# A change to a kernel

A Trainium2 kernel in raw Bass. Each change is traced through the code before it is run; then its result is given, and at the end why.

## The inputs

From the reference program:

~~~python
D_MODEL = 1024
BATCH = 1
SEQ = 512
DEPTH = 1
EPS = 1e-6
A_GROUPS = 8
A_GROUP_DIM = D_MODEL // A_GROUPS
A_WIDTH = A_GROUPS * A_GROUP_DIM
CHUNK = 128
B_HEADS = 8
B_HEAD_DIM = D_MODEL // 16
B_V_DIM = 2 * B_HEAD_DIM
QK_WIDTH = B_HEADS * 2 * B_HEAD_DIM
B_WIDTH = B_HEADS * B_V_DIM
Q_BLOCK = 128
IN_COLS = 2 * A_WIDTH + 2 * QK_WIDTH + B_WIDTH
N_GROUPS = 4
EXPERTS_PER_GROUP = 8
N_EXPERTS = N_GROUPS * EXPERTS_PER_GROUP
TOP_K = 2
D_EXPERT = D_MODEL // 4
MOE_BLOCK = 128
MEM_LEN = 256
HEAD_DIM = 64
NSA_HEADS = 8
NSA_GROUPS = 2
NSA_HPG = NSA_HEADS // NSA_GROUPS
NSA_WIDTH = NSA_HEADS * HEAD_DIM
KV_WIDTH = NSA_GROUPS * HEAD_DIM
CMP_BLOCK = 32
CMP_STRIDE = 16
CMP_HIDDEN = 256
SLC_BLOCK = 64
SLC_TOPK = 16
WINDOW = 512
NSA_Q_BLOCK = 64
FORCE = 1e6
CONV_WIDTH = 512
CONV_KSIZE = 31
MEM_HEADS = 4
MEM_HEAD_DIM = 128
MEM_WIDTH = MEM_HEADS * MEM_HEAD_DIM
N_BRANCH = 3
D_FF = -(-8 * D_MODEL // (3 * 256)) * 256
RMS_EPS = 1e-6
LN_EPS = 1e-5
def setup_inputs(seed=0):
    out = dict(first_inputs(seed))
    for name, value in second_inputs(seed + 1).items():
        if name != "x":
            out[name + "_2"] = value
    return out
def setup_inputs(seed=0):
    import zlib
    import numpy as np
    out = dict(_drawn_inputs(seed))
    spreads = {}
    factors = {'v_norm_g': 3.743,
     'b_s': 2.961,
     'q_norm_g': 4.238,
     'k_norm_g': 2.86,
     'lambda_k1': 5.195,
     'lambda_q2': 5.584,
     'sub_norm_g': 3.944,
     'b_gate': 3.786,
     'b_rg': 5.837,
     'b_re': 4.757,
     'norm_mix_2': 8.0,
     'nsa_qk_norm_2': 8.0,
     'cmp_pos_2': 46.296,
     'conv_b_2': 47.61,
     'conv_ln_g_2': 40.009,
     'conv_ln_b_2': 198.599,
     'norm_mem_2': 8.0,
     'mem_qk_norm_2': 8.0,
     'norm_ffn_2': 14.405}
    for name, (base, spread) in spreads.items():
        noise = np.random.default_rng([zlib.crc32(name.encode()), seed]).standard_normal(out[name].shape)
        drawn = base * np.exp(spread * noise) if base else spread * noise
        out[name] = __import__('jax').numpy.asarray(drawn.astype(out[name].dtype))
    for name, factor in factors.items():
        out[name] = (out[name] * factor).astype(out[name].dtype)
    return out
~~~

## The kernel

This version passes the check below. Parts that the changes do not touch are left out, as marked.

~~~python
from contextlib import ExitStack
import numpy as np
import concourse.bass as bass
from concourse import mybir
ALU = mybir.AluOpType
ACT = mybir.ActivationFunctionType
F32 = mybir.dt.float32
AX = mybir.AxisListType.X
P = 128
D = 1024
T = 512
KD = D // P
NT = T // P
HEADS1 = 8
EXPERTS, GROUPS, EPG, DFE = 32, 4, 8, 256
FE = DFE // P
MEM = 256
NCMP = T // 16 - 1
CMPF = 2
LP = 16
CONVT = 4
TAPS = 31
# ... lines 23 to 27 left out
BIG = 1e30
CH = 1024
R = 6
RS = 4
R32 = mybir.dt.float32r
# ... lines 33 to 40 left out
C0 = {}
NCHUNK = 0
for _name, _n in COUNTS:
# ... lines 44 to 59 stand in the diff
for _name, _n in SMALL:
    S0[_name] = (NSMALL, NSMALL + _n)
# ... lines 62 to 75 left out
def block_program(nc, xT, memT, stream, small, rows, outT, cT_dram, x_dram):
    with ExitStack() as ctx:
        def sb(name, shape):
            return ctx.enter_context(nc.sbuf_tensor(name, shape, F32))
        def sem(name):
            return ctx.enter_context(nc.semaphore(name))
        psum = ctx.enter_context(nc.psum_tensor("psum", [P, 8, 512], F32))
        area_at = -(-nc.sbuf_base // 32) * 32
        area = sb("area", [P, 60, 512])
        area_r = [nc.alloc_sbuf_tensor_at(f"area_r{i}", [P, 2, 512], R32, offset=area_at + 4096 * i) for i in range(30)]
        def tr(i):
            return area_r[i // 2][:, i % 2, :]
        ring = sb("ring", [P, R, CH])
# ... lines 89 to 105 stand in the diff
        den = sb("den", [P, 16])
        negm = sb("negm", [P, 16])
# ... lines 108 to 117 left out
        loads = [sem(f"ring{i}") for i in range(R)]
        weights_used = sem("weights_used")
        w_hi, w_lo = sem("w_hi"), sem("w_lo")
        x_in, params_in, mem_in = sem("x_in"), sem("params_in"), sem("mem_in")
        consts = sem("consts")
        dve_self = sem("dve_self")
        def tile(i, n=512):
            return area[:, i, 0:n]
        def flat(i, n):
            return area[:, i:i + -(-n // 512), :].rearrange("p a b -> p (a b)")[:, 0:n]
        def par(name, i=0, n=1):
            return sml[:, S0[name][0] + i:S0[name][0] + i + n]
        X0, HH1, HL1, U, K, VB, Q, SCR, PT = 40, 0, 8, 16, 24, 32, 40, 48, 56
        YAH, YAL, YBH, YBL = 48, 16, 24, 32
        GATE1, MERGED1, MGH, MGL = 40, [44, 45, 46, 47, 56, 57, 58, 59], 24, 32
        X = 0
# ... lines 134 to 140 stand in the diff
            return nc.alloc_sbuf_tensor_at(name, shape, R32, offset=area_at + 2048 * first)
# ... lines 142 to 151 left out
        before = row[:, 256:384]
# ... lines 153 to 156 left out
            st["norm" + part] = sem(f"norm_{part}")
# ... lines 158 to 163 left out
        S = lambda name: st[name]
        NB = {"n1": 0, "n2": 1, "nx": 2, "nm": 3, "nf": 4}
        for name in ("va_sq", "va_ss", "va_root", "va_out", "u_out", "z_mm", "z_out", "vb_out", "lam_e", "lam_ok",
                     "g1_act", "g1_out", "x1_out", "lg_mm", "rt_max", "rt_exp", "rt_out", "ctt", "ct_out",
                     "ct_dram_ok", "cb_in", "fb_silu", "fb_c", "fb_hid", "fb_y", "fb_add", "mrg1", "mrg2",
                     "pos_mm", "consts2", "flag_ok", "moe_done", "ht_mm", "ht_hi", "ht_lo", "ht_zero",
# ... lines 170 to 176 stand in the diff
            return [(C0["qk"] + j, (HH1, HL1), T, Q + j if j < 8 else K + j - 8,
                     par("qg") if j < 8 else kgs[:, 0:1], ones64, 1.0 / 64) for j in range(16)]
# ... lines 179 to 182 left out
        def q2_entries():
            return ([(C0["q2"] + j, (HH, HL), T, Q2 + j, kgs[:, 1:2], ones64, 1.0 / 64) for j in range(4)]
                    + [(C0["q2"] + 4 + j, (HH, HL), T, QM + j, kgs[:, 2:3], ones, 1.0 / P) for j in range(4)])
        km_tiles = area[:, KM:KM + 2, :].rearrange("p a (b n) -> p (a b) n", n=MEM)
        mem_tiles = area[:, MEMT:MEMT + 4, :].rearrange("p a (b n) -> p (a b) n", n=MEM)
# ... lines 188 to 191 left out
        x2 = area[:, X2:X2 + 2, :].rearrange("p a (g n) -> p a g n", g=2)
# ... lines 193 to 200 stand in the diff
                return lambda k: (mem_part(MEMH, k), mem_part(MEML, k))
# ... lines 202 to 223 left out
        TURNED = {"diff": (1,), "nsa": ("s", "w", "c"), "mem": (0,)}
        PRE = {"diff": "d", "nsa": "n", "mem": "m"}
# ... lines 226 to 230 left out
        def _(sp):
# ... lines 232 to 236 left out
            def segment(lo, hi, freed, less):
                turns = (hi - lo) // R
                with sp.Fori(0, turns) as t:
                    for s in range(R):
                        sp.wait_ge(freed, t * R + (lo + s - less))
                        load(t * R + (lo + s), (lo + s) % R)
                for c in range(lo + turns * R, hi):
                    sp.wait_ge(freed, c - less)
                    load(c, c % R)
            for c in range(R):
# ... lines 247 to 253 stand in the diff
            def link(ins):
                steps[0] += 1
# ... lines 256 to 261 stand in the diff
            link(nc.gpsimd.memset(ones64[0:64, 0:64], 1.0))
            link(nc.gpsimd.memset(ones64[64:128, 64:128], 1.0))
# ... lines 264 to 276 stand in the diff
            link(nc.gpsimd.memset(cmp01[:], 1.0))
            link(nc.gpsimd.affine_select(out=cmp01[:], in_=cmp01[:], compare_op=ALU.is_ge, fill=0.0, base=-31,
                                    pattern=[[P, NT], [-16, NCMP]], channel_multiplier=1))
# ... lines 280 to 283 left out
            def split(lo, hi):
                turns = (hi - lo) // 12
                with pool.Fori(0, turns) as t:
                    for j in range(12):
                        low(t * 12 + (split_no(lo) + j + 1), lo + j)
                for c in range(lo + 12 * turns, hi):
                    low(split_no(c) + 1, c)
            def low(count, c):
# ... lines 292 to 298 stand in the diff
            pool.wait_ge(S("consts2"), 1)
# ... lines 300 to 305 left out
            with pool.If(crowded == 1):
# ... lines 307 to 309 left out
                with pool.Fori(0, GROUPS) as g:
                    pool.wait_ge(S("fb_hid"), g * (EPG * FE) + 1)
# ... lines 312 to 318 stand in the diff
                pe.wait_ge(w_lo, split_no(c) + 1)
            def mm(out, lhsT, rhs, first, last):
                return nc.tensor.matmul(out, lhsT, rhs, start=first, stop=last)
            def mm3(out, lhsT, rhs, first, last):
                mm(out, lhsT[0], rhs[0], first, False)
                mm(out, lhsT[0], rhs[1], False, False)
                return mm(out, lhsT[1], rhs[0], False, last)
            def parts(c, lo, hi):
                return ring_hi[:, c % RS, lo:hi], ring_lo[:, c % RS, lo:hi]
# ... lines 328 to 350 left out
            def normed(name, entries, lag=2):
                n_e = len(entries)
                for j in range(n_e + lag):
                    if j < n_e:
                        c, base, n, _, _, _, _ = entries[j]
                        if j >= 4:
                            pe.wait_ge(S(name + "out"), j - 3)
                        by_tile(c, j % 4, rhs_of(base), n)
                    if j >= lag:
                        jj = j - lag
                        n, mat = entries[jj][2], entries[jj][5]
                        pe.wait_ge(S(name + "sq"), jj + 1)
                        if jj >= 2:
                            pe.wait_ge(S(name + "root"), jj - 1)
                        mm(psum[:, 4 + jj % 2, 0:n], mat[:], area[:, (SCR if name == "qk" else SCR2) + jj % 2, 0:n],
                           True, True).then_inc(
                            S(name + "sum"), 1)
            def attention(kind):
                units, maps = score_items(kind)
                a, nm, nt = PRE[kind], len(maps), len(TURNED[kind])
                for u in range(len(units) + 3):
                    if u < len(units):
                        h, i = units[u]
                        for mi, m in enumerate(maps):
# ... lines 375 to 385 stand in the diff
# ... lines 386 to 412 left out
            def waited(hi, lo, ready, base, do):
                def of(k):
                    if do:
                        pe.wait_ge(ready, base + k + 1)
                    return tr(hi + k), tr(lo + k)
# ... lines 418 to 424 stand in the diff
                    pe.wait_ge(S("va_out"), 4)
                token_major(C0["va"] + 4 * hf, 0, tokens(HH1, HL1), NT,
                            lambda k: pe.wait_ge(S("normout"), KD * NB["n1"] + k + 1))
            for j in range(8):
# ... lines 429 to 435 stand in the diff
# ... lines 436 to 447 left out
# ... lines 448 to 453 stand in the diff
                for j in range(4):
# ... lines 455 to 470 stand in the diff
# ... lines 471 to 623 left out
            norm_sum("nx", lambda k: tile(SCR2 + k))
# ... lines 625 to 648 left out
            for c in range(CONVT):
                if c >= 2:
                    pe.wait_ge(S("conv_u"), c - 1)
                for w in range(2):
# ... lines 653 to 669 stand in the diff
# ... lines 670 to 695 left out
            attention("nsa")
# ... lines 697 to 703 stand in the diff
            for c in range(CONVT):
                pe.wait_ge(S("ln_sq"), c + 1)
# ... lines 706 to 754 left out
        def _(act):
            def A(out, in_, f, bias=0.0, scale=1.0, accum=None):
                if accum is not None:
                    return nc.scalar.activation(out, in_, f, bias=bias, scale=scale, accum_out=accum)
                return nc.scalar.activation(out, in_, f, bias=bias, scale=scale)
            used = [0]
            def high(c):
                act.wait_ge(loads[c % R], 16 * (c // R + 1))
                A(ring_hi[:, c % RS, :], ring[:, c % R, :], ACT.Copy).then_inc(w_hi, 1)
            def follow(n):
# ... lines 765 to 778 stand in the diff
            def normed(name, entries, lag=1):
                for j in range(len(entries) + lag):
                    if j < len(entries):
                        c, _, n, _, _, _, _ = entries[j]
                        follow(c + 1)
                        if j >= 2:
                            act.wait_ge(S(name + "sum"), j - 1)
                        A(tile((SCR if name == "qk" else SCR2) + j % 2, n), psum[:, j % 4, 0:n], ACT.Square).then_inc(S(name + "sq"), 1)
                    if j >= lag:
                        jj = j - lag
                        n, inv = entries[jj][2], entries[jj][6]
                        act.wait_ge(S(name + "sum"), jj + 1)
                        if jj >= 2:
                            act.wait_ge(S(name + "out"), jj - 1)
                        A(root[:, jj % 2, 0:n], psum[:, 4 + jj % 2, 0:n], ACT.Sqrt, bias=eps[:, 0:1],
                          scale=inv).then_inc(S(name + "root"), 1)
            def attention(kind):
# ... lines 796 to 798 left out
                for u in range(len(units) + 3):
                    if u < len(units):
                        h, i = units[u]
                        for mi, m in enumerate(maps):
# ... lines 803 to 812 stand in the diff
                                        den[:, t % 16:t % 16 + 1])
                            ins.then_inc(S(a + "e"), 1)
                    if 2 <= u < len(units) + 2:
                        h, i = units[u - 2]
                        for ri, m in enumerate(TURNED[kind]):
# ... lines 818 to 823 left out
                            A(area[0:w, PTS[kind] + r % 4, 0:P * nb], psum[0:w, 4 + r % 2, 0:P * nb], ACT.Copy).then_inc(
                                S(a + "pt"), 1)
# ... lines 826 to 839 stand in the diff
# ... lines 840 to 849 left out
            for hf in range(2):
                follow(C0["vb"] + 4 * hf + 4)
                for t in range(NT):
                    A(vb[:, t, 512 * hf:512 * hf + 512], psum[:, 4 + t, :], ACT.Copy).then_inc(S("vb_out"), 1)
            normed("qk", qk_entries())
# ... lines 855 to 874 stand in the diff
# ... lines 875 to 909 left out
                    def high(p):
                        act.wait_ge(weights_used, g * CPG + (C0["moe"] + GC["w", p] + 4))
                        A(yt_hi[:, p, :].rearrange("p (a b) -> p a b", a=2),
                          psum[:, 4 + 2 * (p % 2):6 + 2 * (p % 2), :], ACT.Copy).then_inc(S("sp_yh"), 1)
# ... lines 914 to 929 left out
# ... lines 930 to 943 stand in the diff
# ... lines 944 to 960 left out
                A(tile(SCR2 + c % 2), psum[:, 5 + 2 * (c % 2), :], ACT.Sigmoid).then_inc(S("conv_sig"), 1)
# ... lines 962 to 975 left out
            norm("nm", lambda k: mem_tiles[:, k, :], lambda k: mem_sq[:, k, :], MEM,
                 ready=lambda k: act.wait_ge(mem_in, 16 * KD) if k == 0 else None, bank=0)
# ... lines 978 to 989 left out
                A(tile(SCR2 + c), tile(CV + c), ACT.Square).then_inc(S("ln_sq"), 1)
# ... lines 991 to 1021 left out
        def _(dve):
# ... lines 1023 to 1027 left out
            def link(ins):
                mark(ins)
                dve.wait_ge(dve_self, steps[0])
            def split(hi, lo, raw):
                link(V.tensor_copy(hi, raw))
                return V.tensor_tensor(lo, raw, hi.bitcast(F32), ALU.subtract)
            def norm(name, src, raw, hi, lo, gain, n=T):
                dve.wait_ge(S("normroot"), NB[name] + 1)
                link(V.reciprocal(root[:, 0, 0:n], root[:, 0, 0:n]))
                for k in range(KD):
                    ins = V.scalar_tensor_tensor(out=raw(k), in0=src(k), scalar=par(gain, k), in1=root[:, 0, 0:n],
                                                 op0=ALU.mult, op1=ALU.mult)
                    if hi is not None:
                        link(ins)
                        ins = split(hi(k), lo(k), raw(k))
                    ins.then_inc(S("normout"), 1)
            def normed(name, entries, dst, between=None):
                for j, (c, _, n, to, gain, _, _) in enumerate(entries):
                    dve.wait_ge(S(name + "root"), j + 1)
                    r = root[:, j % 2, 0:n]
                    link(V.reciprocal(r, r))
                    V.scalar_tensor_tensor(out=dst(j, to), in0=psum[:, j % 4, 0:n], scalar=gain, in1=r,
                                           op0=ALU.mult, op1=ALU.mult).then_inc(S(name + "out"), 1)
                    if between is not None:
# ... lines 1052 to 1064 stand in the diff
            def attention(kind, between=None):
                units, maps = score_items(kind)
                a, nm, nt = PRE[kind], len(maps), len(TURNED[kind])
                for u in range(len(units) + 1):
                    if u < len(units):
                        h, i = units[u]
                        for mi, m in enumerate(maps):
                            t = u * nm + mi
                            n = att_map(kind, h, i, m)[2]
# ... lines 1074 to 1089 stand in the diff
                                src = s
                            V.tensor_reduce(neg, src, AX, ALU.max, negate=True).then_inc(S(a + "nm"), 1)
                    if u >= 1:
                        h, i = units[u - 1]
                        for mi, m in enumerate(maps):
# ... lines 1095 to 1113 left out
                            else:
                                V.tensor_scalar(p, p, d, None, ALU.mult).then_inc(S(a + "p"), 1)
                    if between is not None:
# ... lines 1117 to 1123 stand in the diff
            V.tensor_scalar(kgs[:, 3:4], par("subg"), 1.0 - LAM_INIT, None, ALU.mult).then_inc(S("lam_ok"), 1)
            lam = row[:, ROWS["lam"][0]:ROWS["lam"][1]].rearrange("p (a b n) -> p a b n", a=2, b=2)
# ... lines 1126 to 1133 stand in the diff
                    dve.wait_ge(S("va_sq"), 4 * hf + t + 1)
# ... lines 1135 to 1153 left out
            dve.wait_ge(S("lam_e"), 2)
# ... lines 1155 to 1171 stand in the diff
                    dve.wait_ge(S("g1_act"), 2 * m + j + 1)
                    dve.wait_ge(weights_used, C0["merge1"] + 4 * m + 3 + j)
# ... lines 1174 to 1187 left out
            def first_hot(out, src, mx, w, order):
                link(V.tensor_tensor(out, src, bc(mx, w), ALU.is_equal))
# ... lines 1190 to 1196 stand in the diff
            gl, el = L[:, :, 0:GROUPS], L[:, :, GROUPS:36]
# ... lines 1198 to 1329 left out
            norm("nx", lambda k: tile(X + k), lambda k: tile(SCR2 + k), lambda k: tr(HH + k), lambda k: tr(HL + k),
                 "normmix")
            normed("kv", kv_entries(), lambda j, to: tile(to))
# ... lines 1333 to 1335 left out
            for kv in range(2):
                dve.wait_ge(S("kv_x2"), 4 * kv + 4)
                for g in range(2):
                    src = x2[:, kv, g, :].rearrange("p (n l) -> p l n", l=8)
                    for lh in range(2):
# ... lines 1341 to 1354 stand in the diff
                s = slice(NCMP * g, NCMP * g + NCMP)
                V.scalar_tensor_tensor(out=kc[64 * g:64 * g + 64, 0:NCMP], in0=psum[0:64, 4, s],
                                       scalar=par("nsag", 1)[0:64, :], in1=root[0:64, 0, s],
                                       op0=ALU.mult, op1=ALU.mult).then_inc(S("cmp_out"), 1)
# ... lines 1359 to 1366 stand in the diff
                V.scalar_tensor_tensor(out=tile(CV + c), in0=psum[:, 6, :], scalar=-1.0 / (CONVT * P), in1=tile(CV + c),
                                       op0=ALU.mult, op1=ALU.add).then_inc(S("ln_d"), 1)
# ... lines 1369 to 1374 left out
                V.tensor_tensor(tile(CV + c), tile(CV + c), root[:, 0, :], ALU.mult).then_inc(S("ln_n"), 1)
# ... lines 1376 to 1418 left out
def cols(v):
    return v.reshape(-1, P).T
def layout(a):
    g = lambda n: np.asarray(a[n])[0]
    w_in, w2in = g("w_in"), g("w_in_2")
    wg, ua, ub = tiles_by_m(g("w_gate")), tiles_by_m(g("w_up_a")), tiles_by_m(g("w_up_b"))
    order = [0, 4, 1, 5, 2, 6, 3, 7]
    wq = w2in[:, 0:512].reshape(D, 8, 64)[:, order].reshape(D, 512)
    kv = w2in[:, 512:1280]
# ... lines 1428 to 1434 left out
    parts = [token_major(w_in[:, 1024:2048], 512, 2), tiles_by_m(w_in[:, 0:1024]),
             token_major(w_in[:, 4096:5120], 512, 2), tiles_by_m(w_in[:, 2048:4096]),
             np.stack([wg[:8], wg[8:], ua, ub], 1).reshape(32, P, CH), tiles_by_m(g("w_out"))]
# ... lines 1438 to 1452 left out
    parts += [tiles_by_m(g("w_out_2")), ff[:2 * FH], down[:FH], ff[2 * FH:], down[FH:]]
# ... lines 1454 to 1465 stand in the diff
        g("cmp_pos_2").reshape(2, LP, P).transpose(2, 0, 1).reshape(P, -1)], 1)
# ... lines 1467 to 1482 left out
~~~

## The check

Each version is built for the chip and then run in the instruction-level simulator with its race detector on. The run must end, and the outputs must be finite and agree with the reference within bounds. A version can fail by a data race, a semaphore race, a deadlock, NaN or inf, wrong values, a read of memory that it has not written, or a refusal by the build. The simulator fills memory that was never written with NaN and refuses most reads of bytes that still belong to an earlier tile. The race detector takes semaphore waits and drains, with what follows from them, as order. Queue order serves between TensorE's matmuls and transposes, except in the row-tile case below; on another engine it does not order a compute instruction's write after an earlier compute instruction's read, whatever the distance. It also counts as data races, when nothing orders them, two engines on one PSUM bank and 32-partition quadrant, reads included; two matmuls from different row tiles of one tiling mode into one bank and quadrant; and two Pool instructions in which different Q7 cores both read or both write the same 16 partitions, the cores being counted from each operand's start partition. A wait on an engine's compute instruction covers its earlier compute instructions. Most reads of SBUF or PSUM bytes last written under another tensor's name are refused, padding included.

## Change 1, to the kernel above

~~~diff
--- before.py
+++ after.py
@@ -44,16 +44,17 @@
     C0[_name] = NCHUNK
     NCHUNK += _n
 MOE0, MOE1 = C0["moe"], C0["moe"] + EXPERTS * CPE
+CMP0, CMP1 = C0["cmp"], C0["cmp"] + 8
 def split_no(c):
-    return c if c < MOE0 else c - (MOE1 - MOE0)
+    return c if c < MOE0 else c - (MOE1 - MOE0) - (CMP1 - CMP0 if c >= CMP1 else 0)
 GC = {}
 _c = 0
 for _k, _p in SEQ:
     GC[_k, _p] = _c
     _c += 8 if _k == "h" else 4
-SMALL = [("norm1", 8), ("gv", 8), ("qg", 1), ("kg", 1), ("subg", 1), ("bgate", 16), ("norm2", 8),
+SMALL = [("ws", 8 * P), ("norm1", 8), ("gv", 8), ("qg", 1), ("kg", 1), ("subg", 1), ("bgate", 16), ("norm2", 8),
          ("normmix", 8), ("nsag", 4), ("convw", CONVT * TAPS), ("convb", 4), ("lng", 4), ("lnb", 4),
-         ("normmem", 8), ("memg", 2), ("normffn", 8), ("ws", 8 * P), ("wr", 8 * 36), ("wg", 8 * 24),
+         ("normmem", 8), ("memg", 2), ("normffn", 8), ("wr", 8 * 36), ("wg", 8 * 24),
          ("cw2", 4 * 64), ("pos", 2 * LP)]
 S0 = {}
 NSMALL = 0
@@ -89,17 +90,20 @@
         high_at = -(-nc.sbuf_base // 32) * 32
         ring_hi = ctx.enter_context(nc.sbuf_tensor("ring_hi", [P, RS, CH], R32))
         ring_lo = ctx.enter_context(nc.sbuf_tensor("ring_lo", [P, RS, CH], R32))
+        small_at = -(-nc.sbuf_base // 32) * 32
         sml = sb("sml", [P, NSMALL])
+        slopes = nc.alloc_sbuf_tensor_at("slopes", [P, HEADS1, P], R32, offset=small_at + 4 * S0["ws"][0])
         row = sb("row", [P, NROWS])
         ones = sb("ones", [P, P])
         ones64 = sb("ones64", [P, P])
         ident = sb("ident", [P, P])
-        dist = sb("dist", [P, 512])
-        diagneg = sb("diagneg", [P, P])
+        dist = ctx.enter_context(nc.sbuf_tensor("dist", [P, 512], R32))
+        diagbig = ctx.enter_context(nc.sbuf_tensor("diagbig", [P, P], R32))
         cmpneg = sb("cmpneg", [P, NT, NCMP])
         cmp01 = sb("cmp01", [P, NT, NCMP])
         root = sb("root", [P, 2, 512])
         eps = sb("eps", [P, 2])
+        pick = sb("pick", [P, 15])
         kgs = sb("kgs", [P, 4])
         lamt = sb("lamt", [P, 8])
         lamp = sb("lamp", [P, 2, 64])
@@ -134,7 +138,7 @@
         VA = K
         HF, HG, CBT = 48, 8, 16
         HH, HL, Q2, QM, KSW, KM, VM, VSW, UP, CV, ON, OM = 8, 16, 24, 28, 32, 34, 36, 38, 40, 4, 0, 40
-        SCR2, PT2, KVC, X2, XP, XPH, XPL, MEMT, MEMH, MEML = 45, 53, 57, 55, 0, 4, 28, 24, 28, 4
+        SCR2, PT2, KVC, X2, XP, MEMT, MEMH, MEML = 45, 53, 57, 55, 0, 24, 28, 0
         ONH, ONL, CVH, CVL, OMH, OML, GATE2 = 24, 28, 32, 36, 45, 49, 53
         X3, FFH, FFL, AH, AL, SIL, RAW = 8, 16, 0, 24, 35, 46, 50
         def rounded(name, first, shape):
@@ -170,7 +174,7 @@
                      "sp_sel", "sp_t", "sp_selT", "sp_c", "sp_cs", "sp_g", "sp_ga", "sp_gd", "sp_silu", "sp_hid",
                      "sp_T", "sp_hT", "sp_yh", "sp_yl", "sp_s", "sp_x", "vm_out",
                      "vsw_out", "gn_mm", "gn_act", "kv_raw", "kv_x2", "kv_xp", "cmp_gelu", "cmp_mm", "cmp_out", "cmp_root",
-                     "conv_sig", "conv_out", "conv_u", "ln_sum", "ln_d", "ln_sq", "ln_root", "ln_n", "ln_out",
+                     "conv_sig", "conv_out", "conv_pool", "on_rec", "on_bc", "on_norm", "ya_split", "conv_u", "ln_sum", "ln_d", "ln_sq", "ln_root", "ln_n", "ln_out",
                      "g2_act", "g2_out", "x3_out", "ff_silu", "ff_out", "fin", "xf_out", "br_split", "x_spilled", "g2_on", "stored"):
             st[name] = sem(name)
         def qk_entries():
@@ -193,8 +197,6 @@
         NW = LP * 2 * NCMP
         xp_raw = [flat(XP + 2 * kv, NW) for kv in range(2)]
         xp = [w.rearrange("p (l g n) -> p l g n", l=LP, g=2) for w in xp_raw]
-        def window_part(base, kv):
-            return area_r[base // 2 + kv][:].rearrange("p a b -> p (a b)")[:, 0:NW]
         upad = flat(UP, CONVT * (T + TAPS - 1)).rearrange("p (c n) -> p c n", c=CONVT)
         def rhs_of(pair):
             if pair is None:
@@ -247,7 +249,9 @@
                 load(c, c)
             segment(R, MOE0 + R, w_lo, R - 1)
             segment(MOE0 + R, MOE1 + R, weights_used, R - 1)
-            segment(MOE1 + R, NCHUNK, w_lo, R - 1 + MOE1 - MOE0)
+            segment(MOE1 + R, CMP0 + R, w_lo, R - 1 + MOE1 - MOE0)
+            segment(CMP0 + R, CMP1 + R, weights_used, R - 1)
+            segment(CMP1 + R, NCHUNK, w_lo, R - 1 + MOE1 - MOE0 + CMP1 - CMP0)
         @block.gpsimd
         def _(pool):
             steps = [0]
@@ -256,6 +260,8 @@
                 ins.then_inc(consts, 1)
                 pool.wait_ge(consts, steps[0])
             link(nc.gpsimd.memset(ones[:], 1.0))
+            link(nc.gpsimd.memset(pick[:], 0.0))
+            link(nc.gpsimd.memset(pick[:, 7:8], 1.0))
             link(nc.gpsimd.memset(eps[:, 0:1], EPS))
             link(nc.gpsimd.memset(eps[:, 1:2], LN_EPS))
             link(nc.gpsimd.memset(ones64[:], 0.0))
@@ -264,13 +270,16 @@
             link(nc.gpsimd.memset(ident[:], 0.0))
             link(nc.gpsimd.affine_select(out=ident[:], in_=ident[:], compare_op=ALU.not_equal, fill=1.0, base=0,
                                     pattern=[[-1, P]], channel_multiplier=1))
-            link(nc.gpsimd.iota(dist[:], pattern=[[-1, 512]], base=384, channel_multiplier=1,
+            far, diag = tile(PT), tile(PT + 1, P)
+            link(nc.gpsimd.iota(far, pattern=[[-1, 512]], base=384, channel_multiplier=1,
                                 allow_small_or_imprecise_dtypes=True))
-            link(nc.gpsimd.affine_select(out=dist[:], in_=dist[:], compare_op=ALU.is_ge, fill=BIG, base=384,
-                                    pattern=[[-1, 512]], channel_multiplier=1))
-            link(nc.gpsimd.memset(diagneg[:], 0.0))
-            link(nc.gpsimd.affine_select(out=diagneg[:], in_=diagneg[:], compare_op=ALU.is_ge, fill=-BIG, base=0,
-                                    pattern=[[-1, P]], channel_multiplier=1))
+            link(nc.gpsimd.affine_select(out=far, in_=far, compare_op=ALU.is_ge, fill=BIG, base=384,
+                                         pattern=[[-1, 512]], channel_multiplier=1))
+            link(nc.gpsimd.tensor_copy(dist[:], far))
+            link(nc.gpsimd.memset(diag, 0.0))
+            link(nc.gpsimd.affine_select(out=diag, in_=diag, compare_op=ALU.is_ge, fill=BIG, base=0,
+                                         pattern=[[-1, P]], channel_multiplier=1))
+            link(nc.gpsimd.tensor_copy(diagbig[:], diag))
             link(nc.gpsimd.memset(cmpneg[:], 0.0))
             link(nc.gpsimd.affine_select(out=cmpneg[:], in_=cmpneg[:], compare_op=ALU.is_ge, fill=-BIG, base=-31,
                                     pattern=[[P, NT], [-16, NCMP]], channel_multiplier=1))
@@ -292,7 +301,22 @@
                 pool.wait_ge(w_hi, count)
                 nc.gpsimd.tensor_tensor(ring_lo[:, c % RS, :], ring[:, c % R, :], ring_hi[:, c % RS, :].bitcast(F32),
                                         ALU.subtract).then_inc(w_lo, 1)
-            split(0, MOE0)
+            split(0, C0["vb"] + RS)
+            pool.wait_ge(S("z_mm"), 8)
+            for h in range(HEADS1):
+                link(nc.gpsimd.tensor_scalar(slopes[:, h, :], ident[:], -2.0 ** (-(h + 1)), None, ALU.mult))
+            split(C0["vb"] + RS, C0["merge1"] + RS)
+            pool.wait_ge(S("do"), 4 * HEADS1)
+            heads = area[0:8, PT + 2:PT + 4, :].rearrange("p a (b n) -> p (a b) n", n=P)
+            link(nc.gpsimd.memset(heads, 0.0))
+            nc.gpsimd.affine_select(out=heads, in_=heads, compare_op=ALU.not_equal, fill=1.0, base=0,
+                                    pattern=[[-1, HEADS1], [0, P]], channel_multiplier=1).then_inc(S("on_rec"), 1)
+            pool.wait_ge(S("dt"), 4 * HEADS1)
+            for k in range(KD):
+                link(nc.gpsimd.tensor_copy(tr(YAH + k), tile(U + k)))
+                nc.gpsimd.tensor_tensor(tr(YAL + k), tile(U + k), tr(YAH + k).bitcast(F32), ALU.subtract).then_inc(
+                    S("ya_split"), 1)
+            split(C0["merge1"] + RS, MOE0)
             pool.wait_ge(S("z_out"), 8)
             nc.gpsimd.iota(slot, pattern=[[1, SLOTS]], base=0, channel_multiplier=0,
                            allow_small_or_imprecise_dtypes=True).then_inc(S("consts2"), 1)
@@ -312,7 +336,22 @@
                     for e in range(EPG):
                         pool.dma_start(tile(CBT + e), cT_dram[bass.ds(g * EPG + e, 1), :].partition_broadcast(
                             P).rearrange("p a n -> p (a n)")).then_inc(S("cb_in"), 16)
-            split(MOE1, NCHUNK)
+            split(MOE1, CMP0)
+            split(CMP1, C0["merge2"] + RS)
+            pool.wait_ge(S("conv_u"), CONVT)
+            for s in range(2 * TAPS):
+                tap, c = divmod(s, 2)
+                c += 2
+                src, w = upad[:, c, tap:tap + T], par("convw", c * TAPS + tap)
+                if tap == 0:
+                    ins = nc.gpsimd.tensor_scalar(tile(CV + c), src, w, par("convb", c), ALU.mult, ALU.add)
+                else:
+                    term = tile(KVC + s % 2)
+                    pool.wait_ge(S("conv_pool"), s - 1)
+                    link(nc.gpsimd.tensor_scalar(term, src, w, None, ALU.mult))
+                    ins = nc.gpsimd.tensor_tensor(tile(CV + c), tile(CV + c), term, ALU.add)
+                ins.then_inc(S("conv_pool"), 1)
+            split(C0["merge2"] + RS, NCHUNK)
         @block.tensor
         def _(pe):
             def wait_chunk(c):
@@ -375,11 +414,13 @@
                             t = u * nm + mi
                             q, k, n = att_map(kind, h, i, m)
                             if t >= 4:
-                                pe.wait_ge(S(a + ("nm" if kind == "diff" else "e")), t - 3)
+                                pe.wait_ge(S(a + "e"), t - 3)
                             masked = kind == "nsa" and m != "c"
-                            ins = mm(psum[:, t % 4, 0:n], q, k, True, not masked)
+                            ins = mm(psum[:, t % 4, 0:n], q, k, True, not masked and kind != "diff")
                             if masked:
-                                ins = mm(psum[:, t % 4, n - P:n], ident[:], diagneg[:], False, True)
+                                ins = mm(psum[:, t % 4, n - P:n], slopes[:, 0, :], diagbig[:], False, True)
+                            if kind == "diff":
+                                ins = mm(psum[:, t % 4, 0:n], slopes[:, h, :], dist[:, 512 - n:512], False, True)
                             ins.then_inc(S(a + "s"), 1)
                     if 2 <= u < len(units) + 2:
                         h, i = units[u - 2]
@@ -418,7 +459,7 @@
                 return of
             def tokens(hi, lo):
                 return lambda k, t: (tr(hi + k)[:, P * t:P * t + P], tr(lo + k)[:, P * t:P * t + P])
-            pe.wait_ge(consts, 3)
+            pe.wait_ge(consts, 5)
             norm_sum("n1", lambda k: tile(SCR + k))
             for hf in range(2):
                 if hf:
@@ -429,7 +470,7 @@
                 if j >= 4:
                     pe.wait_ge(S("u_out"), j - 3)
                 by_tile(C0["u"] + j, 4 + j % 4, rhs_of((HH1, HL1)))
-            pe.wait_ge(consts, 17)
+            pe.wait_ge(consts, 21)
             pe.wait_ge(S("va_out"), 8)
             va = flat(VA, NT * D).rearrange("p (t n) -> p t n", t=NT)
             for g in range(8):
@@ -448,6 +489,7 @@
             pe.wait_ge(S("vb_out"), 8)
             normed("qk", qk_entries())
             pe.wait_ge(S("qkout"), 16)
+            pe.wait_ge(consts, 21 + HEADS1)
             attention("diff")
             for m in range(KD):
                 c, b = C0["merge1"] + 4 * m, 4 * (m % 2)
@@ -455,16 +497,20 @@
                     if m == 0 and j == 2:
                         for h in range(8):
                             pe.wait_ge(S("onsq"), h + 1)
-                            if h >= 2:
-                                pe.wait_ge(S("onroot"), h - 1)
-                            mm(psum[:, 6 + h % 2, :], ones[:], tile(PT + h % 2), True, True).then_inc(S("onsum"), 1)
-                        pe.wait_ge(S("onroot"), 8)
+                            mm(psum[0:8, 6, :], pick[:, 7 - h:15 - h], tile(PT + h % 2), h == 0, h == 7).then_inc(
+                                S("onsum"), 1)
+                        pe.wait_ge(S("on_rec"), 2)
+                        for h in range(8):
+                            if h >= 4:
+                                pe.wait_ge(S("on_norm"), h - 3)
+                            mm(psum[:, 4 + h % 4, :], area[0:8, PT + 2 + h // 4, P * (h % 4):P * (h % 4) + P],
+                               root[0:8, 0, :], True, True).then_inc(S("on_bc"), 1)
                     if m >= 2:
                         pe.wait_ge(S("g1_act") if j < 2 else S("g1_out"), 2 * (m - 2) + j % 2 + 1)
                     if m == 0 and j == 2:
-                        pe.wait_ge(S("onout"), 15)
+                        pe.wait_ge(S("ya_split"), 8)
                     if m == 0 and j == 3:
-                        pe.wait_ge(S("onout"), 16)
+                        pe.wait_ge(S("onout"), 8)
                     by_tile(c + j, b + j, rhs_of(((HH1, HL1), (HH1, HL1), (YAH, YAL), (YBH, YBL))[j]))
             for m in range(KD):
                 if m >= 4:
@@ -653,17 +699,16 @@
                     by_tile(C0["conv"] + 2 * c + w, 4 + 2 * (c % 2) + w, rhs_of((HH, HL)))
             cw2 = sml[:, S0["cw2"][0]:S0["cw2"][1]].rearrange("p (k f n) -> p k f n", k=2, f=CMPF)
             for kv in range(2):
-                pe.wait_ge(S("kv_xp"), kv + 1)
+                pe.wait_ge(S("kv_xp"), 4 * kv + 4)
                 for q in range(4):
-                    c = C0["cmp"] + 4 * kv + q
-                    wait_chunk(c)
+                    c = CMP0 + 4 * kv + q
+                    pe.wait_ge(loads[c % R], 16 * (c // R + 1))
                     for l in range(4):
                         for f in range(CMPF):
-                            ins = mm3(psum[:, 2 * kv + f, 0:2 * NCMP],
-                                      parts(c, 256 * l + P * f, 256 * l + P * f + P),
-                                      tuple(window_part(b, kv)[:, 2 * NCMP * (4 * q + l):2 * NCMP * (4 * q + l + 1)]
-                                            for b in (XPH, XPL)),
-                                      q == 0 and l == 0, q == 3 and l == 3)
+                            ins = mm(psum[:, 2 * kv + f, 0:2 * NCMP],
+                                     ring[:, c % R, 256 * l + P * f:256 * l + P * f + P],
+                                     xp_raw[kv][:, 2 * NCMP * (4 * q + l):2 * NCMP * (4 * q + l + 1)],
+                                     q == 0 and l == 0, q == 3 and l == 3)
                     ins.then_inc(weights_used, 1)
             pe.wait_ge(S("conv_u"), CONVT)
             pe.wait_ge(S("cmp_gelu"), 4)
@@ -697,7 +742,8 @@
             pe.wait_ge(S("nov"), 4)
             attention("mem")
             pe.wait_ge(S("mov"), 4)
-            pe.wait_ge(S("conv_out"), CONVT * TAPS)
+            pe.wait_ge(S("conv_out"), 2 * TAPS)
+            pe.wait_ge(S("conv_pool"), 2 * TAPS)
             for c in range(CONVT):
                 ins = mm(psum[:, 6, :], ones[:], tile(CV + c), c == 0, c == CONVT - 1)
             ins.then_inc(S("ln_sum"), 1)
@@ -765,14 +811,16 @@
                 for q in range(used[0] + 1, n + 1):
                     act.wait_ge(weights_used, q)
                     c = q - 1 + RS
-                    if c < MOE0 or MOE1 <= c < NCHUNK:
+                    if c < MOE0 or MOE1 <= c < CMP0 or CMP1 <= c < NCHUNK:
                         high(c)
                 used[0] = max(used[0], n)
-            def norm(name, src, sq, n=T, ready=None, bank=7):
+            def norm(name, src, sq, n=T, ready=None, bank=7, then=None):
                 for k in range(KD):
                     if ready is not None:
                         ready(k)
                     A(sq(k), src(k), ACT.Square).then_inc(S("normsq"), 1)
+                if then is not None:
+                    then()
                 act.wait_ge(S("normsum"), NB[name] + 1)
                 A(root[:, 0, 0:n], psum[:, bank, 0:n], ACT.Sqrt, bias=eps[:, 0:1], scale=1.0 / D).then_inc(
                     S("normroot"), 1)
@@ -803,10 +851,12 @@
                             t = u * nm + mi
                             n = att_map(kind, h, i, m)[2]
                             act.wait_ge(S(a + "nm"), t + 1)
-                            if t >= 8 and kind != "diff" and m != "c":
+                            if t >= 8 and kind == "diff":
+                                act.wait_ge(S("dt"), (t - 8) // 2 + 1)
+                            elif t >= 8 and m != "c":
                                 act.wait_ge(S(a + "t"), t - 7)
                             p = tile(SCRS[kind] + t % 8, n)
-                            if kind == "diff" or m == "c":
+                            if m == "c":
                                 ins = A(p, p, ACT.Exp, negm[:, t % 16:t % 16 + 1], 1.0, den[:, t % 16:t % 16 + 1])
                             else:
                                 ins = A(p, psum[:, t % 4, 0:n], ACT.Exp, negm[:, t % 16:t % 16 + 1], 1.0,
@@ -826,14 +876,15 @@
                     if u >= 3 and (u - 3) % per == per - 1:
                         grp = (u - 3) // per
                         act.wait_ge(S(a + "o"), u - 2)
+                        if kind == "mem" and grp == 0:
+                            act.wait_ge(S("conv_pool"), 2 * TAPS)
                         A(tile(OUT[kind] + grp), psum[:, 6 + grp % 2, :], ACT.Copy).then_inc(S(a + "ov"), 1)
             act.dma_start(sml[:], small).then_inc(params_in, 16)
             act.dma_start(row[:], rows.partition_broadcast(P).rearrange("p a n -> p (a n)")).then_inc(params_in, 16)
-            act.wait_ge(consts, 3)
+            act.wait_ge(consts, 5)
             norm("n1", lambda k: tile(X0 + k), lambda k: tile(SCR + k),
-                 ready=lambda k: act.wait_ge(x_in, 16 * KD) if k == 0 else None)
-            for c in range(RS):
-                high(c)
+                 ready=lambda k: act.wait_ge(x_in, 16 * KD) if k == 0 else None,
+                 then=lambda: [high(c) for c in range(RS)])
             for hf in range(2):
                 follow(C0["va"] + 4 * hf + 4)
                 for t in range(NT):
@@ -855,20 +906,17 @@
             act.wait_ge(S("lam_e"), 1)
             A(lamt[:, 2:4], lamt[:, 0:2], ACT.Exp).then_inc(S("lam_e"), 1)
             attention("diff")
-            for j in range(9):
-                if j < 8:
-                    act.wait_ge(S("dov"), j + 1)
-                    if j >= 2:
-                        act.wait_ge(S("onsum"), j - 1)
-                    A(tile(PT + j % 2), tile(Q + j), ACT.Square).then_inc(S("onsq"), 1)
-                if j >= 1:
-                    follow(C0["merge1"] + 2)
-                    act.wait_ge(S("onsum"), j)
-                    if j >= 3:
-                        act.wait_ge(S("onout"), 2 * (j - 2))
-                    A(root[:, (j - 1) % 2, :], psum[:, 6 + (j - 1) % 2, :], ACT.Sqrt, eps[:, 0:1], 1.0 / P).then_inc(
-                        S("onroot"), 1)
-            act.wait_ge(S("onout"), 16)
+            for j in range(8):
+                act.wait_ge(S("dov"), j + 1)
+                if j == 0:
+                    act.wait_ge(S("do"), 4 * HEADS1)
+                if j >= 2:
+                    act.wait_ge(S("onsum"), j - 1)
+                A(tile(PT + j % 2), tile(Q + j), ACT.Square).then_inc(S("onsq"), 1)
+            follow(C0["merge1"] + 2)
+            act.wait_ge(S("onsum"), 8)
+            A(root[0:8, 0, :], psum[0:8, 6, :], ACT.Sqrt, eps[0:8, 0:1], 1.0 / P).then_inc(S("onroot"), 1)
+            act.wait_ge(S("onout"), 8)
             for m in range(KD):
                 if m >= 2:
                     act.wait_ge(S("mrg1"), m - 1)
@@ -930,14 +978,15 @@
             with act.Else():
                 gathered()
             act.wait_ge(S("moe_done"), 1)
-            for k in range(KD):
-                act.dma_start(mem_tiles[:, k, :], memT[k]).then_inc(mem_in, 16)
+            used[0] = MOE1
+            def loads2():
+                for c in range(RS):
+                    high(MOE1 + c)
+                for k in range(KD):
+                    act.dma_start(mem_tiles[:, k, :], memT[k]).then_inc(mem_in, 16)
+            norm("nx", lambda k: tile(X + k), lambda k: tile(SCR2 + k), then=loads2)
             for k in range(KD):
                 act.dma_start(x_dram[k], tile(X + k)).then_inc(S("x_spilled"), 16)
-            used[0] = MOE1
-            for c in range(RS):
-                high(MOE1 + c)
-            norm("nx", lambda k: tile(X + k), lambda k: tile(SCR2 + k))
             follow(C0["vsw"] + 2)
             for t in range(NT):
                 A(vsw[:, t, :], psum[:, t, 0:256], ACT.Copy).then_inc(S("vsw_out"), 1)
@@ -1052,13 +1101,13 @@
                         between(j)
             def conv_taps(lo, hi):
                 for s in range(lo, hi):
-                    tap, c = divmod(s, CONVT)
+                    tap, c = divmod(s, 2)
                     src = upad[:, c, tap:tap + T]
                     w = par("convw", c * TAPS + tap)
                     if tap == 0:
                         ins = V.tensor_scalar(tile(CV + c), src, w, par("convb", c), ALU.mult, ALU.add)
                     else:
-                        dve.wait_ge(S("conv_out"), s - CONVT + 1)
+                        dve.wait_ge(S("conv_out"), s - 1)
                         ins = V.scalar_tensor_tensor(out=tile(CV + c), in0=src, scalar=w, in1=tile(CV + c),
                                                      op0=ALU.mult, op1=ALU.add)
                     ins.then_inc(S("conv_out"), 1)
@@ -1074,16 +1123,9 @@
                             s, p = psum[:, t % 4, 0:n], tile(SCRS[kind] + t % 8, n)
                             neg = negm[:, t % 16:t % 16 + 1]
                             dve.wait_ge(S(a + "s"), t + 1)
-                            if t >= 8 and kind == "diff":
-                                dve.wait_ge(S("dt"), (t - 8) // 2 + 1)
                             if t >= 8 and m == "c":
                                 dve.wait_ge(S("nt"), t - 7)
-                            if kind == "diff":
-                                slope = 2.0 ** (-(h + 1))
-                                link(V.scalar_tensor_tensor(out=p, in0=dist[:, 512 - n:512], scalar=-slope, in1=s,
-                                                            op0=ALU.mult, op1=ALU.add))
-                                src = p
-                            elif m == "c":
+                            if m == "c":
                                 link(V.tensor_tensor(p, s, cmpneg[:, i, :], ALU.add))
                                 src = p
                             else:
@@ -1117,7 +1159,8 @@
                         between(u)
             maps_gate = {"c": 0, "s": 1, "w": 2}
             dve.wait_ge(params_in, 32)
-            dve.wait_ge(consts, 17)
+            norm("n1", lambda k: tile(X0 + k), lambda k: tile(SCR + k), lambda k: tr(HH1 + k), lambda k: tr(HL1 + k),
+                 "norm1")
             V.tensor_scalar(kgs[:, 0:1], par("kg"), 0.125, None, ALU.mult).then_inc(S("lam_ok"), 1)
             V.tensor_scalar(kgs[:, 1:2], par("nsag"), 0.125, None, ALU.mult).then_inc(S("lam_ok"), 1)
             V.tensor_scalar(kgs[:, 2:3], par("memg"), float(P) ** -0.5, None, ALU.mult).then_inc(S("lam_ok"), 1)
@@ -1126,8 +1169,7 @@
             link(V.tensor_tensor(lamp[:], lam[:, :, 0, :], lam[:, :, 1, :], ALU.mult))
             V.tensor_reduce(lamt[:, 0:2], lamp[:], AX, ALU.add).then_inc(S("lam_e"), 1)
             dve.wait_ge(S("lam_ok"), 4)
-            norm("n1", lambda k: tile(X0 + k), lambda k: tile(SCR + k), lambda k: tr(HH1 + k), lambda k: tr(HL1 + k),
-                 "norm1")
+            dve.wait_ge(consts, 21)
             va = flat(VA, NT * D).rearrange("p (t n) -> p t n", t=NT)
             for hf in range(2):
                 for t in range(NT):
@@ -1155,17 +1197,14 @@
             link(V.tensor_tensor(lamt[:, 5:6], lamt[:, 3:4], lamt[:, 2:3], ALU.subtract))
             link(V.tensor_scalar(lamt[:, 4:5], lamt[:, 5:6], -LAM_INIT, None, ALU.add))
             attention("diff")
-            split(tr(YAH), tr(YAL), tile(U)).then_inc(S("onout"), 1)
-            for j in range(8):
-                dve.wait_ge(S("onroot"), j + 1)
-                link(V.reciprocal(root[:, j % 2, :], root[:, j % 2, :]))
-                link(V.scalar_tensor_tensor(out=tile(Q + j), in0=tile(Q + j), scalar=kgs[:, 3:4], in1=root[:, j % 2, :],
-                                            op0=ALU.mult, op1=ALU.mult))
-                if j < 7:
-                    link(split(tr(YBH + j), tr(YBL + j), tile(Q + j)))
-                    split(tr(YAH + j + 1), tr(YAL + j + 1), tile(U + j + 1)).then_inc(S("onout"), 2)
-                else:
-                    split(tr(YBH + j), tr(YBL + j), tile(Q + j)).then_inc(S("onout"), 1)
+            dve.wait_ge(S("onroot"), 1)
+            V.reciprocal(root[0:8, 0, :], root[0:8, 0, :]).then_inc(S("on_rec"), 1)
+            for h in range(8):
+                dve.wait_ge(S("on_bc"), h + 1)
+                V.scalar_tensor_tensor(out=tile(Q + h), in0=tile(Q + h), scalar=kgs[:, 3:4], in1=psum[:, 4 + h % 4, :],
+                                       op0=ALU.mult, op1=ALU.mult).then_inc(S("on_norm"), 1)
+                dve.wait_ge(S("on_norm"), h + 1)
+                split(tr(YBH + h), tr(YBL + h), tile(Q + h)).then_inc(S("onout"), 1)
             for m in range(KD):
                 g = [tile(GATE1 + (2 * m + j) % 4) for j in range(2)]
                 for j in range(2):
@@ -1190,7 +1229,7 @@
                 link(V.tensor_tensor(out, out, order.unsqueeze(1).to_broadcast([P, NT, w]), ALU.mult))
                 link(V.tensor_reduce(rs[:, 9, :], out, AX, ALU.max))
                 link(V.tensor_tensor(out, out, bc(rs[:, 9, :], w), ALU.is_equal))
-            order = dist[:, 384 - 100:384 - 100 + EXPERTS]
+            order = dist[:, 384 - 100:384 - 100 + EXPERTS].bitcast(F32)
             br = row[:, ROWS["br"][0]:ROWS["br"][1]].unsqueeze(1).to_broadcast([P, NT, 36])
             dve.wait_ge(S("lg_mm"), 1)
             link(V.tensor_tensor(L, psum[:, 6, 0:144].rearrange("p (t n) -> p t n", t=NT), br, ALU.add))
@@ -1341,14 +1380,13 @@
                         ins = V.tensor_tensor(xp[kv][:, 8 * lh:8 * lh + 8, g, :], src[:, :, lh:lh + NCMP],
                                               pos[:, kv, 8 * lh:8 * lh + 8].unsqueeze(2).to_broadcast([P, 8, NCMP]),
                                               ALU.add)
-                        link(ins)
-                split(window_part(XPH, kv), window_part(XPL, kv), xp_raw[kv]).then_inc(
-                    S("kv_xp"), 1)
+                        ins.then_inc(S("kv_xp"), 1)
             for c in range(CONVT):
                 dve.wait_ge(S("conv_sig"), c + 1)
                 V.tensor_tensor(upad[:, c, TAPS - 1:TAPS - 1 + T], tile(SCR2 + c % 2), psum[:, 4 + 2 * (c % 2), :],
                                 ALU.mult).then_inc(S("conv_u"), 1)
             dve.wait_ge(S("conv_u"), CONVT)
+            conv_taps(0, 22)
             dve.wait_ge(S("cmp_root"), 1)
             link(V.reciprocal(root[0:64, 0, 0:2 * NCMP], root[0:64, 0, 0:2 * NCMP]))
             for g in range(2):
@@ -1359,8 +1397,8 @@
             norm("nm", lambda k: mem_tiles[:, k, :], lambda k: mem_tiles[:, k, :], lambda k: mem_part(MEMH, k),
                  lambda k: mem_part(MEML, k), "normmem", MEM)
             normed("km", km_entries(), lambda j, to: km_tiles[:, j, :])
-            normed("q2", q2_entries(), lambda j, to: tile(to), between=lambda j: conv_taps(8 * j, 8 * j + 8))
-            attention("nsa", between=lambda u: conv_taps(64 + 2 * u, min(64 + 2 * u + 2, CONVT * TAPS)))
+            normed("q2", q2_entries(), lambda j, to: tile(to), between=lambda j: conv_taps(22 + j, 23 + j))
+            attention("nsa", between=lambda u: conv_taps(30 + u, min(31 + u, 2 * TAPS)))
             attention("mem")
             dve.wait_ge(S("ln_sum"), 1)
             for c in range(CONVT):
@@ -1454,12 +1492,12 @@
     stream = np.concatenate(parts, 0)
     two = lambda v: np.concatenate([v, v])[:, None]
     small = np.concatenate([
-        cols(g("norm1_g")), g("v_norm_g").T, two(g("q_norm_g")), two(g("k_norm_g")), g("sub_norm_g")[:, None],
+        g("w_s").transpose(2, 0, 1).reshape(P, -1), cols(g("norm1_g")), g("v_norm_g").T, two(g("q_norm_g")), two(g("k_norm_g")), g("sub_norm_g")[:, None],
         cols(g("b_gate")), cols(g("norm2_g")), cols(g("norm_mix_2")),
         np.concatenate([g("nsa_qk_norm_2"), g("nsa_qk_norm_2")], 1).T,
         g("conv_w_2").reshape(TAPS, CONVT, P).transpose(2, 1, 0).reshape(P, -1), cols(g("conv_b_2")),
         cols(g("conv_ln_g_2")), cols(g("conv_ln_b_2")), cols(g("norm_mem_2")), g("mem_qk_norm_2").T,
-        cols(g("norm_ffn_2")), g("w_s").transpose(2, 0, 1).reshape(P, -1),
+        cols(g("norm_ffn_2")),
         np.concatenate([g("w_rg"), g("w_re")], 1).reshape(KD, P, 36).transpose(1, 0, 2).reshape(P, -1),
         wgn.reshape(KD, P, 24).transpose(1, 0, 2).reshape(P, -1),
         g("cmp_w2_2").reshape(2, CMPF, P, 64).transpose(2, 0, 1, 3).reshape(P, -1),
~~~

### Trace

Step 1. The hunks, in order.
- `split_no`, `CMP0/CMP1`: cmp chunks lose their hi/lo split. `SMALL`: `ws` moves first.
- `slopes` aliases `ws` in `sml`. `dist` and `diagbig` become R32. `pick` is added.
- `MEML` goes 4→0. `XPH`, `XPL` and `window_part` go. Semaphores `conv_pool`, `on_rec`, `on_bc`, `on_norm`, `ya_split` appear.
- SP: three segments after MoE. Pool: new constants, `slopes`, `heads`, the YA split, half the conv taps.
- PE: diff bias by matmul, `pick`/`heads` norm, plain fp32 cmp, changed waits.
- ACT: `follow` skips cmp, `then=` hooks, new exp waits, one Sqrt, a `conv_pool` wait.
- DVE: earlier n1, no bias op, new out-norm, unsplit XP, taps on c=0,1 only. `layout` reorders `small`.

Step 2. Constants. Links now: ones 1, pick 3, eps 5, ones64 8, ident 10, far/dist 13, diag/diagbig 16, cmpneg 18, cmp01 20. The old printed count is 16 against a wait of 17, so the omitted lines hold one link and the new total is 21. `consts, 5` covers ones, pick and eps. Slopes add 8, so `21 + HEADS1` = 29 covers them. `far` and `diag` sit in tiles 56 and 57, while n1 uses 0-15 and 40-55, and PE waits 29 before diff attention first puts PT data there.

Step 3. Do `slopes` overwrite live `ws`? `S0["ws"]` starts at 0, so the bytes are 4 KiB at `small_at`. Pool writes them after `pool.wait_ge(S("z_mm"), 8)`, and the z matmuls are the `ws` readers. The params DMA is earlier through DVE's `params_in` wait and `va_out`. Later matmuls read under the name `slopes`, written under that name. The numpy order puts `g("w_s")` first and drops it after `norm_ffn_2`, which matches.

Step 4. Can Pool stall the ring? `split(0, C0["vb"] + RS)` ends at vb+3, whose high needs `weights_used` = vb, meaning all u chunks; z follows on PE with no vb chunk needed. The second split ends at merge1+3, whose high needs all qk chunks used. PE then needs only merge1+0 and merge1+1 before `ya_split` 8. Neither stall closes a cycle.

Step 5. Diff bias. `slopes[:, h, :]` is diagonal -2^-(h+1), so the product with `dist[:, 512-n:512]` adds -slope·dist; masked entries get about -1e30·slope, finite. Off-diagonal zeros times 1e30 stay 0. Distances are integers up to 511. For nsa, -0.5·BIG is still a mask. Both operands of each bias matmul are R32 and written as R32 by Pool. The first matmul has start True and stop False, the second closes the group.

Step 6. Diff lifetimes. DVE reduces bank t%4, ACT exps it after `dnm`, PE rewrites after `"e", t-3`: bank order holds. ACT writes tile 48+t%8; at t=8 it waits `dt` 1, at t=20 `dt` 7, at t=63 `dt` 28. Each says the unit that held that slot was turned, after DVE's p work. Does this deadlock? Unit u waits for the turn of unit u-4, which PE issues at trip u-2. It does not.

Step 7. Output norm. `pick[:, 7-h:15-h]` has its one in column h: row h of `psum[0:8, 6, :]` receives head h's sum, started at h=0 only. ACT has copied every `dov` bank before the first `onsq`. `heads[p,h,:]` is 1 only for p==h, so each broadcast gives root row h. `on_rec` 2 needs both Pool's select and DVE's reciprocal; nobody waits for 1. Broadcast h=4 reuses bank 4 after `on_norm` 1, h=7 bank 7 after 4. Bank 4 is reused for m=1 after `onout` 8. The DVE op has one PSUM input, and its split waits `on_norm` h+1.

Step 8. YA. Pool writes 48-55 after `dt` 32, so all turns have read them. YAL+k = 16+k is U+k, an in-place elementwise subtraction following a linked copy. `heads` takes 58-59 after `do` 32, when PT reads are over. DVE's merged writes there come after all eight `on_bc`. These Pool operands start at partition 0, so each core keeps its own partitions.

Step 9. Is a cmp slot reloaded too soon? Segment MOE1+R..CMP0+R waits `w_lo` ≥ c-5-(MOE1-MOE0), which is `split_no(c-6)+1`. The next waits `weights_used` ≥ c-5, so PE has used raw chunk c-6. The last subtracts 8 more, matching `split_no`. PE itself waits `loads[c % R]`. Pool resumes at CMP1 with count `split_no(CMP1)+1`, and ACT high skips the same eight.

Step 10. Cmp operands. `ring` and `xp_raw` are both F32 and last written under `ring` and `area`. Two lh by two g give 4 incs per kv, so PE waits 4 then 8. XP 0-3 is overwritten by MEML only after DVE passes `cmp_root`, behind PE's cmp reads. ON at 0-3 comes after PE's later mem work.

Step 11. Is x spilled before tiles 4-7 are written? The old XPH wrote 4-7 at the same point, and any wait there lies in omitted lines 1333-1335. The spill is now issued after nx's Sqrt rather than before; a full-count semaphore wait is indifferent to that. Pool passes `conv_u` 4 only after DVE's earlier work, so it inherits this order. The lines that would show the spill wait are omitted.

Step 12. Conv. DVE: 22 taps, 8 in q2 (22..29), then 30+u; 32 nsa units plus one trip reach 61. Pool: s=2 waits `conv_pool` 1, s=3 waits 2, s=61 waits 60. Term 57+s%2 is rewritten at s+2 after count s+1, covering its add. These are KVC tiles, whose x2 production precedes `conv_u`. ACT waits `conv_pool` 62 before tile 40, the start of upad. PE waits both 62s before the layernorm sum. Pool's start needs w_hi through merge2+3, which `follow` of the last q2 chunk gives if q2 directly precedes merge2; that stream order is in omitted lines.

Step 13. Reordered starts. ACT's first highs follow the n1 Squares and precede the normsum wait; PE's norm_sum needs no chunk. The same holds for nx. DVE n1 needs only `params_in` and the root. `order` bitcasts `dist` to F32 under the same name, values p+100-e, positive and distinct.

Step 14. No fault appears on the printed lines. The riskiest new access is Pool's write of `slopes` over `ws`, closed by `pool.wait_ge(S("z_mm"), 8)`, with Pool's late conv reads of upad next, closed by ACT's `conv_pool` wait. What remains is in omitted lines: the spill wait, the chunk order and the `mem_sq` placement. The forecast is a pass.

Verdict before the run: it passes the check (chance of passing: 79 in 100).

### Result

The version passed the check.

## Why change 1 passed

A near version read memory that it had not written, or went out of bounds:

~~~text
RuntimeError: Attempt to read data for sbuf tensor area (id: 6) accessed memory that's potentially conflicting with
  - area_r2_51 (line 86, 
~~~

From that version to this one:

~~~diff
--- before.py
+++ after.py
@@ -139,5 +139,5 @@
         HF, HG, CBT = 48, 8, 16
         HH, HL, Q2, QM, KSW, KM, VM, VSW, UP, CV, ON, OM = 8, 16, 24, 28, 32, 34, 36, 38, 40, 4, 0, 40
-        SCR2, PT2, KVC, X2, XP, MEMT, MEMH, MEML = 45, 53, 57, 55, 0, 24, 28, 4
+        SCR2, PT2, KVC, X2, XP, MEMT, MEMH, MEML = 45, 53, 57, 55, 0, 24, 28, 0
         ONH, ONL, CVH, CVL, OMH, OML, GATE2 = 24, 28, 32, 36, 45, 49, 53
         X3, FFH, FFL, AH, AL, SIL, RAW = 8, 16, 0, 24, 35, 46, 50
~~~

The place most likely to break is where the low half of the normalised memory lands. `conv_taps(0, 22)` now runs before `norm("nm", ...)`, so the sums in `tile(CV + c)` (CV = 4; tiles 4 and 5 on DVE) are live when that norm writes `mem_part(MEML, k)`.

The near version differs only in `MEML` = 4. Its message names a read of `area` that conflicts with `area_r2_51`. `area_r[2]` sits at `area_at + 4096 * 2`, which is tiles 4 and 5. The likely reader is therefore DVE's next tap, `in1=tile(CV + c)` in `normed("q2", ...)`, meeting bytes the norm wrote under the R32 name. The rule is the check's: most reads of bytes last written under another name are refused. Real sums would also be lost; on a chip, not run.

The kernel before the change also had `MEML` = 4. There every tap came after the norm, and tap 0 writes the tile afresh.

With `MEML` = 0 the low half falls on the XP tiles 0 to 3. PE's cmp matmuls read those through `xp_raw`, and DVE passes `dve.wait_ge(S("cmp_root"), 1)` before overwriting them. The increment of that semaphore and the body of `mem_part` are left out.

The trace in hindsight. The forecast was right. Step 10 comes nearest to the deciding point: it clears `MEML` against XP through `cmp_root`. No step sets `MEML` against CV, although step 1 lists "`MEML` goes 4→0" and step 12 follows the taps, so the overlap that forced the move went unseen.

The counts hold when redone: 21 constants, waits of 1, 7 and 28 on `dt`, 22 + 8 taps, then 30+u.

Step 2's extra link, step 10's `cmp_root` order, step 11's spill wait and step 12's unit count and chunk order rest on left-out lines. The pass settles those doubts for the simulator only.

To carry over. When accumulation into a scratch tile is moved ahead of another phase, check every tile that phase writes, aliases under other dtypes included, against the now live accumulator, and then check the new home's last readers.
